# A change to a kernel

A Trainium2 kernel in Tile for eight cores. Each change is traced through the code before it is run; then its result is given, and at the end why.

## The inputs

From the reference program:

~~~python
D_MODEL = 1024
BATCH = 1
SEQ = 1024
DEPTH = 1
CTX_LEN = 256
GRID_W = 64
MIX_WIDTH = D_MODEL
POOL_WIDTH = MIX_WIDTH // 2
POOL_GROUPS = 4
POOL_GROUP_W = POOL_WIDTH // POOL_GROUPS
POOL_WINDOWS = (2, 4, 8, 16)
GLA_WIDTH = MIX_WIDTH - POOL_WIDTH
GLA_HEADS = 4
GLA_DV = GLA_WIDTH // GLA_HEADS
GLA_DK = GLA_DV // 2
GLA_QK = GLA_HEADS * GLA_DK
GATE_RANK = 16
GATE_NORM = 16.0
CHUNK = 32
N_EXPERTS = 16
N_GROUPS = 4
EXPERTS_PER_GROUP = N_EXPERTS // N_GROUPS
TOP_K = 2
D_EXPERT = D_MODEL // 2
MOE_BLOCK = 128
N_MOD = 6
EPS = 1e-6
IN_SPLITS = (POOL_WIDTH, POOL_WIDTH + GLA_QK, POOL_WIDTH + 2 * GLA_QK,
             POOL_WIDTH + 2 * GLA_QK + GLA_WIDTH, POOL_WIDTH + 2 * GLA_QK + 2 * GLA_WIDTH)
IN_WIDTH = IN_SPLITS[-1] + 2 * GATE_RANK
kernel_name = "hybrid_pool_gla_moe_prefix_dit"
_drawn_inputs = setup_float32
def setup_float32(seed: int = 0) -> dict:
    key = jax.random.key(0)
    ks = jax.random.split(key, 22)
    nrm = lambda kk, shape, scale: scale * jax.random.normal(kk, shape, jnp.float32)
    return {
        "x": nrm(ks[0], (BATCH, SEQ, D_MODEL), 1.0),
        "c": nrm(ks[1], (BATCH, D_MODEL), 1.0),
        "ctx": nrm(ks[2], (BATCH, CTX_LEN, D_MODEL), 1.0),
        "c_ctx": nrm(ks[3], (D_MODEL,), 1.0),
        "w_mod": nrm(ks[4], (DEPTH, D_MODEL, N_MOD * D_MODEL), 0.5 * D_MODEL ** -0.5),
        "b_mod": nrm(ks[5], (DEPTH, N_MOD * D_MODEL), 0.02),
        "norm1": 1.0 + nrm(ks[6], (DEPTH, D_MODEL), 0.05),
        "norm2": 1.0 + nrm(ks[7], (DEPTH, D_MODEL), 0.05),
        "w_in": nrm(ks[8], (DEPTH, D_MODEL, IN_WIDTH), D_MODEL ** -0.5),
        "w_gk2": nrm(ks[9], (DEPTH, 2, GATE_RANK, GLA_QK), GATE_RANK ** -0.5),
        "b_gk": nrm(ks[10], (DEPTH, 2, GLA_QK), 0.5),
        "w_pool": nrm(ks[11], (DEPTH, POOL_GROUPS, POOL_GROUP_W, POOL_GROUP_W), POOL_GROUP_W ** -0.5),
        "pool_scale": 1.0 + nrm(ks[12], (DEPTH, POOL_WIDTH), 0.1),
        "gla_gain": 1.0 + nrm(ks[13], (DEPTH, GLA_DV), 0.05),
        "w_out": nrm(ks[14], (DEPTH, MIX_WIDTH, D_MODEL), MIX_WIDTH ** -0.5),
        "w_router": nrm(ks[15], (D_MODEL, N_EXPERTS), D_MODEL ** -0.5),
        "router_bias": nrm(ks[16], (N_EXPERTS,), 0.01),
        "w1": nrm(ks[17], (DEPTH, N_EXPERTS, D_MODEL, D_EXPERT), D_MODEL ** -0.5),
        "w3": nrm(ks[18], (DEPTH, N_EXPERTS, D_MODEL, D_EXPERT), D_MODEL ** -0.5),
        "w2": nrm(ks[19], (DEPTH, N_EXPERTS, D_EXPERT, D_MODEL), D_EXPERT ** -0.5),
        "norm_f": 1.0 + nrm(ks[20], (D_MODEL,), 0.05),
    }
def setup_float32(seed=0):
    import zlib
    import numpy as np
    out = dict(_drawn_inputs(seed))
    spreads = {}
    factors = {'ctx': 4.025, 'c_ctx': 4.714, 'gla_gain': 3.256}
    for name, (base, spread) in spreads.items():
        noise = np.random.default_rng([zlib.crc32(name.encode()), seed]).standard_normal(out[name].shape)
        drawn = base * np.exp(spread * noise) if base else spread * noise
        out[name] = __import__('jax').numpy.asarray(drawn.astype(out[name].dtype))
    for name, factor in factors.items():
        out[name] = (out[name] * factor).astype(out[name].dtype)
    return out
def setup_inputs():
    return {k: jnp.asarray(v).astype(jnp.bfloat16) for k, v in setup_float32(0).items()}
~~~

## The kernel

This version passes the check below. Parts that the changes do not touch are left out, as marked.

~~~python
import numpy as np
import ml_dtypes
from concourse import mybir, bass
from concourse.libnrt import PhysicalAddress, get_dma_mask_from_physical, logical_to_physical_core_id
ALL = ("core_a", "core_b", "hbm")
GRP = [list(range(8))]
BF = mybir.dt.bfloat16
F32 = mybir.dt.float32
I32 = mybir.dt.int32
ENG = (mybir.EngineType.PE, mybir.EngineType.Activation, mybir.EngineType.DVE, mybir.EngineType.Pool, mybir.EngineType.SP)
OP = mybir.AluOpType
AF = mybir.ActivationFunctionType
AX = mybir.AxisListType
CAP = 40
GROUPS = ((0, 16), (16, 16), (32, 8))
NJ = len(GROUPS)
WINDOWS = (2, 4, 8, 16)
BIG = 1e30
def input_shard_spec():
    return {
        "x": (None, ALL, None),
        "ctx": (None, ALL, None),
        "c": (None, ALL),
        "c_ctx": (ALL,),
        "w_mod": (None, ALL, None),
    }
def _box(n, w):
    m = np.zeros((n, n))
    for i in range(n):
        lo, hi = max(i - w // 2, 0), min(i + w - w // 2, n)
        m[lo:hi, i] = 1.0 / (hi - lo)
    return m
def _tables():
    t = np.arange(128)
    s = t[:, None]
    i = t[None, :]
    ident = np.eye(128)
    kt = np.zeros((128, 2, 4, 128))
    qt = np.zeros((128, 2, 128))
# ... lines 40 to 50 left out
    iota = np.tile(1.0 + np.arange(CAP)[None, :], (128, 1)).astype(float)
    early = np.concatenate([ident, np.ones((128, 128))], 1)
    late = np.concatenate([
        kst.reshape(128, -1), kt.reshape(128, -1), qt.reshape(128, -1), mask.reshape(128, -1), iota], 1)
    rows = np.zeros((8, 128, 4, 8, 2))
    cols = np.zeros((128, 5, 128))
    p = np.arange(128)
    for g, w in enumerate(WINDOWS):
        rm, cm = _box(16, w), _box(64, w)
        for a in range(8):
# ... lines 61 to 67 left out
def kernel(tc, ins, outs):
    nc = tc.nc
    V, A, T, G, S = nc.vector, nc.scalar, nc.tensor, nc.gpsimd, nc.sync
# ... lines 71 to 76 left out
    def bc(ap, shape):
        return ap.to_broadcast(shape)
    def after(load, inst):
        tc.add_manual_dep(load.ins, inst.ins.name,
                          mybir.DependencyInfo(mybir.DependencyClass.Sync, mybir.DependencyReason.DATA),
                          reason="load issue order")
    with tc.sbuf_pool(name="rx", bufs=1) as rx, tc.sbuf_pool(name="sb", bufs=1) as sb, \
            tc.sbuf_pool(name="wk", bufs=1) as wk, tc.psum_pool(name="ps", bufs=8) as ps, tc.manual_schedule():
        def bank(shape, dt=F32, name="bank"):
            return ps.tile(shape, dt, tag="b", name=name)
        def warmup(n):
            w = bank([128, 256], name="wb")
            for _ in range(n):
                T.matmul(w[:], ident, early[:], start=True, stop=True)
        def sload(dst, src, eng=None):
            return (eng or S).dma_start(out=dst, in_=src)
        m1g = rx.tile([128, 8, 32], F32, name="m1g")
        m2g = rx.tile([128, 8, 32], F32, name="m2g")
        kvr = rx.tile([128, 8, 2, 2, 33], BF, name="kvr")
        snr = rx.tile([128, 8, 2, 32], BF, name="snr")
        ug = rx.tile([128, 8, 512], BF, name="ug")
        xrecv = [[rx.tile([128, 8, 4 * CAP], BF, name=f"xrecv{e}{i}") for i in range(2)] for e in range(2)]
        yrt = [[rx.tile([8 * n, 1024], BF, name=f"yrecv{i}{c0}") for c0, n in GROUPS] for i in range(2)]
        warm = sb.tile([1, 2], F32, name="warm")
        V.memset(warm[:], 0.0)
        def preload(func, src=None):
            A.activation(warm[:, 1:2], warm[:, 0:1] if src is None else src, func)
        preload(AF.Tanh)
        cp = sb.tile([2, 128], BF, name="cp")
        sload(cp[0:1, :], ins["c"][:, :])
        sload(cp[1:2, :], ins["c_ctx"][:].rearrange("(o p) -> o p", o=1), A)
        wm1 = sb.tile([128, 2048], BF, tag="wm1", name="wm1")
        sload(wm1[:], ins["w_mod"][0, :, 0:2048])
        early = sb.tile([128, 256], BF, name="early")
        sload(early[:], early_d[:, :], A)
        xt = sb.tile([128, 1024], BF, name="xt")
        sload(xt[:], ins["x"][0, :, :])
        ct = sb.tile([32, 1024], BF, name="ct")
        sload(ct[:], ins["ctx"][0, :, :], A)
        ident = early[:, 0:128]
        ones = early[:, 128:256]
        vp = sb.tile([69, 128], BF, name="vp")
        sload(vp[0:48, :], ins["b_mod"][0, :].rearrange("(a p) -> a p", p=128), G)
        sload(vp[48:56, :], ins["norm1"][0, :].rearrange("(a p) -> a p", p=128), G)
        winQK = sb.tile([128, 8, 512], BF, tag="W0", name="winQK")
        def load_win(lo, hi, tag, nm):
            t = winQK[:, :, lo - 512:hi - 512] if tag == "W0" else sb.tile([128, 8, hi - lo], BF, tag=tag, name="win" + nm)
            return t, sload(t[:], ins["w_in"][0, :, lo:hi].rearrange("(k p) f -> p k f", p=128))
# ... lines 125 to 128 left out
        w2g = sb.tile([33, 512], BF, name="w2g")
# ... lines 130 to 133 left out
        late = sb.tile([128, late_np.shape[1]], BF, name="late")
        KST = late[:, 0:256].rearrange("p (d f) -> p d f", d=2)
        KT = late[:, 256:1280].rearrange("p (d f) -> p d f", d=2)
        QT = late[:, 1280:1536].rearrange("p (d f) -> p d f", d=2)
        MASK = late[:, 1536:1792].rearrange("p (d f) -> p d f", d=2)
        TRI = KST[:, 1, :]
        IOTA = late[:, 1792:1792 + CAP]
        mhalf = sb.tile([128, 4], F32, name="mhalf")
        V.memset(mhalf[:], -0.5)
        onesf = sb.tile([128, 128], F32, name="onesf")
        V.memset(onesf[:], 1.0)
        ss = sb.tile([128, 1], F32, name="ss")
        ssc = sb.tile([32, 1], F32, name="ssc")
        rT = sb.tile([33, 160], BF, name="rT")
        V.memset(rT[32:33, :], 1.0)
        mone = sb.tile([128, 1], F32, name="mone")
        V.memset(mone[:], -1.0)
        rp = sb.tile([128, 8], F32, name="rp")
        V.memset(rp[:], -BIG)
        rpg = sb.tile([128, 8], F32, name="rpg")
        V.memset(rpg[:], -BIG)
        gsc = sb.tile([128, 8], F32, name="gsc")
        V.memset(gsc[:], -2.0 * BIG)
        ncap = sb.tile([1, 1], F32, name="ncap")
        V.memset(ncap[:], -float(CAP))
        gates = {}
        wm2 = sb.tile([128, 4096], BF, tag="wm2", name="wm2")
        rowt = sb.tile([128, 64], BF, name="rowt")
        colt = sb.tile([128, 5, 128], BF, name="colt")
        wpool = sb.tile([128, 4, 128], BF, name="wpool")
        wr = sb.tile([128, 8, 16], BF, name="wr")
        rbias = sb.tile([128, 16], BF, name="rbias")
        wouth = [sb.tile([128, 4, 1024], BF, tag=f"og{i}", name=f"wout{i}") for i in range(2)]
        normfb = sb.tile([128, 1024], BF, name="normfb")
# ... lines 168 to 186 left out
        with tc.collective(replica_groups=GRP, sems=9 + 2 * NJ,
# ... lines 188 to 190 left out
            def gather(dst, src_, pat, mode):
                r = free.pop(0)
                inc = cc.remote_dma_broadcast_einops(dst, src_, remote_sem=r, **{mode: pat})
                cc.wait_inc(r, inc, acquire=[dst])
            th0 = wk.tile([2, 128], F32, name="th0")
            A.activation(th0[:], cp[:], AF.Tanh, scale=0.5)
            preload(AF.Softplus, th0[0:1, 0:1])
            cs = wk.tile([2, 128], F32, name="cs")
            V.scalar_tensor_tensor(cs[:], th0[:], 1.0, cp[:], OP.add, OP.mult)
            csb = wk.tile([2, 128], BF, name="csb")
            V.tensor_scalar(csb[:], cs[:], 0.5, None, OP.mult)
            pc = bank([128, 2], F32)
            T.matmul(pc[:], csb[:], ident[0:2, 0:2], start=True, stop=True)
            cT = sb.tile([128, 2], BF, name="cT")
            cTi = V.tensor_copy(cT[:], pc[:])
            pm1 = bank([128, 16, 2])
            for c in range(16):
                T.matmul(pm1[:, c, :], wm1[:, c * 128:(c + 1) * 128], cT[:], start=True, stop=True)
            m1 = sb.tile([128, 32], F32, name="m1")
            m1i = V.tensor_copy(m1[:], pm1[:].rearrange("p a b -> p (a b)"))
            after(gates["m1"], cTi)
            gather(m1g[:], m1[:], "R p f -> S p R f", "repeat")
            def rstd_of(ss, n, width, nm):
                p = ss.shape[0]
                m = wk.tile([p, width], F32, name=nm + "_m")
                V.tensor_scalar(m[:], ss, 1.0 / n, 1e-6, OP.mult, OP.add)
                r = sb.tile([p, width], F32, name=nm)
                G.tensor_tensor(r[:], m[:], mhalf[0:p, 0:width], OP.pow)
                return r
            junk = wk.tile([128, 1024], BF, tag="junk", name="junk")
            A.activation(junk[:], xt[:], AF.Square, accum_out=ss[:, 0:1])
            rsx = rstd_of(ss[:, 0:1], 1024.0, 1, "rsx")
            junk2 = wk.tile([32, 1024], BF, tag="junk2", name="junk2")
            A.activation(junk2[:], ct[:], AF.Square, accum_out=ssc[:])
            rsc = rstd_of(ssc[:], 1024.0, 1, "rsc")
            xn = sb.tile([128, 1024], BF, tag="xn", name="xn")
            V.tensor_scalar(xn[:], xt[:], rsx[:, 0:1], None, OP.mult)
            pv = bank([128, 69], F32)
            T.matmul(pv[:], vp[:], ident[0:69, 0:69], start=True, stop=True)
            vT = sb.tile([128, 69], F32, name="vT")
            V.tensor_copy(vT[:], pv[:])
            bm, n1T, n2T, psT = vT[:, 0:48], vT[:, 48:56], vT[:, 56:64], vT[:, 64:68]
            gT5 = sb.tile([128, 1], F32, name="gT5")
            V.tensor_scalar(gT5[:], vT[:, 68:69], 0.5, None, OP.mult)
            cn = sb.tile([32, 1024], BF, tag="cn", name="cn")
            V.tensor_scalar(cn[:], ct[:], rsc[0:32, 0:1], None, OP.mult)
            warmup(10)
            px = [bank([128, 4, 128], BF, name=f"px{i}") for i in range(2)]
            pcx = bank([128, 8, 32], BF, name="pcx")
            for k in range(8):
                T.transpose(px[k % 2][:, k // 2, 0:128], xn[:, k * 128:(k + 1) * 128], ident)
            for k in range(8):
                T.transpose(pcx[:, k, :], cn[:, k * 128:(k + 1) * 128], ident[0:32, 0:32])
            pxr = bank([128, 8, 128], BF)
            for k in range(8):
                T.transpose(pxr[:, k, :], xt[:, k * 128:(k + 1) * 128], ident)
            warmup(4)
            m1r = wk.tile([128, 16, 2], F32, name="m1r")
            V.tensor_reduce(m1r[:].rearrange("p a b -> p (a b)"), m1g[:].rearrange("p r f -> p f r"), AX.X, OP.add)
            mA = sb.tile([128, 8, 2], F32, name="mA")
            mB = sb.tile([128, 8, 2], F32, name="mB")
            b1 = bc(bm[:, 0:16].rearrange("p (a o) -> p a o", o=1), [128, 16, 2])
            n1p = wk.tile([128, 8, 2], F32, name="n1p")
# ... lines 254 to 257 left out
            hcf = wk.tile([128, 8, 32], F32, tag="junk2", name="hcf")
            V.tensor_tensor(hcf[:], pcx[:], bc(mA[:, :, 1:2], [128, 8, 32]), OP.mult)
            hc_ = sb.tile([128, 8, 32], BF, name="hc_")
            G.tensor_tensor(hc_[:], hcf[:], bc(mB[:, :, 1:2], [128, 8, 32]), OP.add)
            hx = []
            for k in range(8):
                h = sb.tile([128, 128], BF, name=f"hx{k}")
# ... lines 265 to 270 left out
            xT = sb.tile([128, 8, 128], BF, name="xT")
            pr = bank([32, 160])
            for k in range(8):
                T.matmul(pr[:, 0:128], winR[:, k, :], hx[k][:], start=(k == 0), stop=(k == 7), skip_group_check=True)
            for k in range(8):
                T.matmul(pr[:, 128:160], winR[:, k, :], hc_[:, k, :], start=False, stop=(k == 7), skip_group_check=True)
            V.tensor_copy(rT[0:32, :], pr[:])
            V.tensor_copy(xT[:], pxr[:])
            negi = sb.tile([128, 128], BF, name="negi")
            V.tensor_scalar(negi[:], ident, -1.0, None, OP.mult)
            pkvc = bank([128, 6, 32])
            for m in range(2):
# ... lines 283 to 291 left out
            kvs = sb.tile([128, 8, 2, 2, 33], BF, name="kvs")
            kvw = kvs[:].rearrange("p (a q) x d c -> p x d a q c", a=2)
            spx = sb.tile([128, 512], BF, name="spx")
            spc = sb.tile([32, 512], BF, name="spc")
# ... lines 296 to 298 left out
            rowm = sb.tile([128, 64, 64], BF, tag="rowm", name="rowm")
            def rows_of(g):
                G.tensor_tensor(rowm[:, g * 16:g * 16 + 16, :], bc(colt[:, 4:5, 0:64], [128, 16, 64]),
                                bc(rowt[:, g * 16:g * 16 + 16].rearrange("p (a o) -> p a o", o=1), [128, 16, 64]), OP.mult)
# ... lines 303 to 305 left out
            vx = [sb.tile([128, 256], BF, name=f"vx{i}") for i in range(2)]
            pe = [bank([n, 2, 256], name=f"pe{n}") for n in (128, 32)]
            for x_, (sp, n) in enumerate(((spx, 128), (spc, 32))):
                for d in range(2):
                    T.matmul(pe[x_][:, d, :], KST[0:n, d, 0:n], sp[:, d * 256:(d + 1) * 256], start=True, stop=True)
            ptot = bank([128, 2, 4])
            for x_, (sp, n) in enumerate(((spx, 128), (spc, 32))):
                for c4 in range(4):
                    T.matmul(ptot[:, x_, c4:c4 + 1], sp[:, c4 * 128:(c4 + 1) * 128], ones[0:n, 0:1], start=True, stop=True)
            for m in range(4):
                for k in range(8):
                    T.matmul(pkvc[:, 2 + m, :], winV[:, k, m * 128:m * 128 + 128], hc_[:, k, :], start=(k == 0), stop=(k == 7))
            kvcT = sb.tile([128, 6, 32], BF, name="kvcT")
            eks = []
            for x_, n in enumerate((128, 32)):
                ek = wk.tile([n, 2, 256], BF, tag=("ea0", "ek1")[x_], name=f"ek{x_}")
# ... lines 322 to 326 left out
            khx = wk.tile([128, 2, 256], BF, tag="ea1", name="khx")
# ... lines 328 to 333 left out
            for m in range(6):
                T.transpose(pkt[:, m, :] if m < 2 else pvt[:, m - 2, :], kvcT[:, m, :], ident)
            vc = sb.tile([32, 512], BF, name="vc")
            khc = wk.tile([32, 2, 256], BF, tag="kh1", name="khc")
            V.tensor_copy(vx[0][:], pvx[0][:])
            A.copy(vc[:], pvt[:].rearrange("p a f -> p (a f)"))
            V.tensor_tensor(khc[:], eks[1][:], bc(pkt[:].rearrange("p (o a) f -> p o (a f)", o=1), [32, 2, 256]), OP.mult)
            def vsl(h):
                return vx[h // 2][:, (h % 2) * 128:(h % 2) * 128 + 128]
            def state(x_, a):
                pk = bank([128, 2, 128], name="pk")
                for d in range(2):
                    for par in range(2):
                        h = a * 2 + par
                        kh_ = (khx, khc)[x_]
                        T.matmul(pk[64 * par:64 * par + 64, d, :], kh_[:, d, h * 64:h * 64 + 64],
                                 vsl(h) if x_ == 0 else vc[:, h * 128:(h + 1) * 128], start=True, stop=True)
                dst = kvs[:, a * 4:a * 4 + 4, x_, :, 0:32].rearrange("p q d c -> p d q c")
                sr = pk[:].rearrange("p d (q c) -> p d q c", c=32)
                return V.tensor_copy(dst, sr) if a == 0 else A.copy(dst, sr)
            state(0, 0)
            for k in range(8):
# ... lines 356 to 363 left out
            for c4 in range(4):
# ... lines 365 to 370 left out
                ea = wk.tile([128, 4, 128], BF, name=f"ea{c4}")
                eb = wk.tile([128, 2, 128], BF, name=f"eb{c4}")
# ... lines 373 to 376 left out
            qkT = [sb.tile([128, 2, 128], BF, name=f"qkT{i}") for i in range(2)]
            qT, kT = qkT
            def qk(i):
                for m in range(2):
                    for k in range(8):
                        T.matmul(pqk[i][:, m, :], winQK[:, k, (2 * i + m) * 128:(2 * i + m) * 128 + 128], hx[k][:], start=(k == 0), stop=(k == 7))
                A.activation(qkT[i][:], pqk[i][:], AF.Copy, scale=(0.125, 1.0)[i])
# ... lines 384 to 387 left out
            u = sb.tile([128, 512], BF, name="u")
            A.copy(u[:], pu[:])
            qk(0)
            kts = [sb.tile([128, 4, 128], BF, tag=f"kt{c4}", name=f"kt{c4}") for c4 in range(4)]
            qts = [sb.tile([128, 2, 128], BF, name=f"qt{c4}") for c4 in range(4)]
            def key(c4, eng):
                eng.tensor_tensor(kts[c4][:], eas[c4][0][:], bc(kT[:, c4 % 2:c4 % 2 + 1, :], [128, 4, 128]), OP.mult)
# ... lines 395 to 397 left out
            af = sb.tile([128, 8, 4], F32, name="af")
            V.tensor_copy(af[:], kvr[:].rearrange("p r x d c -> p r (x d) c")[:, :, :, 32])
            sst_ = [[sb.tile([128, 32], F32, name=f"st{d}{i}") for i in range(2)] for d in range(2)]
            sns = sb.tile([128, 8, 2, 32], BF, name="sns")
            sf = sb.tile([128, 2, 8, 32], F32, name="sf")
            def chain_step(d, o, p_, a_, kv_):
                V.scalar_tensor_tensor(o, p_, a_, kv_, OP.mult, OP.add)
# ... lines 405 to 421 left out
            tick = sb.tile([1, 1], F32, name="tick")
# ... lines 423 to 430 left out
            thg = wk.tile([128, 512], F32, tag="f2k", name="thg")
            A.activation(thg[:], pg[:], AF.Tanh, scale=0.5)
            sTs = {}
            for d in range(2):
                for par in range(2):
# ... lines 436 to 441 left out
                    sT = sb.tile([128, 2, 128], BF, name=f"sT{d}{par}")
                    V.tensor_tensor(sT[:], pp[:], bc(MASK[:, d:d + 1, :], [128, 2, 128]), OP.mult)
                    sTs[d, par] = sT
            sg = wk.tile([128, 512], F32, tag="f2k2", name="sg")
            V.scalar_tensor_tensor(sg[:], thg[:], 1.0, pg[:], OP.add, OP.mult)
            po = [bank([128, 2, 128], name="po0"), bank([128, 2, 128], name="po1")]
            for par in range(2):
                for pair in range(2):
                    h = pair * 2 + par
                    for d in range(2):
                        T.matmul(po[par][:, pair, :], sTs[d, par][:, pair, :], vsl(h),
                                 start=(d == 0 and pair == 0), stop=False, skip_group_check=True)
            for par in range(2):
                for pair in range(2):
                    for d in range(2):
                        T.matmul(po[par][:, pair, :], qts[d * 2 + pair][64 * par:64 * par + 64, 1, :],
                                 snr[64 * par:64 * par + 64, pair * 4:pair * 4 + 4, d, :], start=False, stop=(d == 1), skip_group_check=True)
            sso = sb.tile([128, 4], F32, name="sso")
            for par in range(2):
                for pair in range(2):
                    jk = wk.tile([128, 128], BF, name="jk")
# ... lines 463 to 470 left out
            pr1 = sb.tile([128, 4, 128], BF, name="pr1")
            after(gates[1, 0], A.copy(pr1[:], ppool[:]))
            pm2 = bank([128, 32])
            for c in range(32):
                T.matmul(pm2[:, c:c + 1], wm2[:, c * 128:(c + 1) * 128], cT[:, 0:1], start=True, stop=True)
            m2 = sb.tile([128, 32], F32, name="m2")
            A.copy(m2[:], pm2[:])
            gather(m2g[:], m2[:], "R p f -> S p R f", "repeat")
            gl = sb.tile([128, 4, 128], BF, name="gl")
# ... lines 480 to 484 left out
            for g in range(4):
                T.matmul(pp2[:, g, :], u[:, g * 128:(g + 1) * 128], negi[:], start=True, stop=False)
                T.matmul(pp2[:, g, :], pr1[:, g, :], colt[:, g, :], start=False, stop=True)
            pl = sb.tile([128, 4, 128], BF, name="pl")
            V.tensor_copy(pl[:], pp2[:])
            mixP = sb.tile([128, 4, 128], BF, name="mixP")
            mixG = sb.tile([128, 4, 128], BF, name="mixG")
            pgl = bank([128, 4, 128], BF)
            for h in range(4):
                T.transpose(pgl[:, h, :], gl[:, h, :], ident)
            V.tensor_scalar(mixG[:], pgl[:], gT5[:, 0:1], None, OP.mult)
            pm = bank([128, 4, 128])
            for g in range(4):
                T.matmul(pm[:, g, :], wpool[:, g, :], pl[:, g, :], start=True, stop=True)
            V.tensor_tensor(mixP[:], pm[:], bc(psT.rearrange("p (a o) -> p a o", o=1), [128, 4, 128]), OP.mult)
            warmup(8)
            m2v = sb.tile([128, 32], F32, name="m2v")
            V.tensor_reduce(m2v[:], m2g[:].rearrange("p r f -> p f r"), AX.X, OP.add)
            G.tensor_tensor(m2v[:], m2v[:], bm[:, 16:48], OP.add)
            gx1, sx2, gx2 = m2v[:, 0:8], m2v[:, 8:16], m2v[:, 24:32]
            A2 = sb.tile([128, 8], F32, name="A2")
            G.tensor_tensor(A2[:], m2v[:, 16:24], n2T, OP.mult)
            G.tensor_tensor(A2[:], A2[:], n2T, OP.add)
            wr2 = sb.tile([128, 8, 16], F32, name="wr2")
            G.tensor_tensor(wr2[:], wr[:], bc(A2[:].rearrange("p (k o) -> p k o", o=1), [128, 8, 16]), OP.mult)
            lbt = wk.tile([128, 8, 16], F32, name="lbt")
            G.tensor_tensor(lbt[:], wr[:], bc(sx2.rearrange("p (k o) -> p k o", o=1), [128, 8, 16]), OP.mult)
            gd = wk.tile([128, 8, 128], BF, tag="junk", name="gd")
            G.tensor_tensor(gd[:], bc(ident.rearrange("p (o f) -> p o f", o=1), [128, 8, 128]),
                            bc(gx2.rearrange("p (k o) -> p k o", o=1), [128, 8, 128]), OP.mult)
            rb5 = sb.tile([128, 4, 4], F32, name="rb5")
            V.tensor_scalar(rb5[:].rearrange("p a b -> p (a b)"), rbias[:], 0.5, None, OP.add)
            py = [bank([128, 4, 128], name="py0"), bank([128, 4, 128], name="py1")]
            def project(half, cs):
                mx = (mixP, mixG)[half]
                for dch in range(8):
                    for c in cs:
                        T.matmul(py[dch // 4][:, dch % 4, :], wouth[half][:, c, dch * 128:(dch + 1) * 128], mx[:, c, :],
                                 start=(half == 0 and c == 0 and dch % 4 == 0), stop=(half == 1 and c == 3), skip_group_check=True)
            preload(AF.Silu, gl[0:1, 0, 0:1])
            w13s, w2s = [], []
            def load_expert(e, dsts, who):
                lds = [sload(t[:], ins[nm][0, bass.ds(who, 1), :, :].rearrange("o (k p) f -> p (o k) f", p=128))
                       for t, nm in zip(dsts, ("w1", "w3", "w2"))]
                return lds[0]
            def expert_tiles(e, nm):
                return [sb.tile([128, 8, 512], BF, tag=("W0", "W1", "W2", "W3")[2 * e + i], name=f"{nm}up{e}{i}") for i in range(2)] + \
                    [sb.tile([128, 4, 1024], BF, tag=("wm2", "rowm")[e], name=f"{nm}dn{e}")]
            def own_expert(e):
                t = expert_tiles(e, "own")
                w13s.extend(t[0:2])
                w2s.append(t[2])
                return load_expert(e, t, pid * 2 + e)
            own_expert(0)
            project(0, range(4))
            project(1, range(2))
            lbs = sb.tile([128, 16], F32, name="lbs")
            V.tensor_reduce(lbs[:], lbt[:].rearrange("p k e -> p e k"), AX.X, OP.add)
            plb = bank([128, 16])
            T.matmul(plb[:], onesf[:], lbs[:], start=True, stop=True)
            lb = sb.tile([128, 16], F32, name="lb")
            A.copy(lb[:], plb[:])
            project(1, range(2, 4))
            x2T = [wk.tile([128, 4, 128], F32, tag=("f2k", "f2k2")[i], name=f"x2T{i}") for i in range(2)]
            sq = [sb.tile([128, 4, 128], BF, tag="xn", name="sq0"), sb.tile([128, 4, 128], BF, tag="cn", name="sq1")]
            x2b = [sb.tile([128, 4, 128], BF, name=f"x2b{i}") for i in range(2)]
            for dch in range(8):
                V.scalar_tensor_tensor(x2T[dch // 4][:, dch % 4, :], py[dch // 4][:, dch % 4, :], gx1[:, dch:dch + 1], xT[:, dch, :], OP.mult, OP.add)
            A.activation(sq[0][:], x2T[0][:], AF.Square)
            for q in range(2):
                A.activation(sq[1][:, 2 * q:2 * q + 2, :], x2T[1][:, 2 * q:2 * q + 2, :], AF.Square)
            for hf in range(2):
                A.copy(x2b[hf][:], x2T[hf][:])
            plg = bank([128, 16])
            pss = bank([128, 1])
            def logits(ks):
                for k in ks:
                    T.matmul(plg[:], x2T[k // 4][:, k % 4, :], wr2[:, k, :], start=(k == 0), stop=(k == 7))
            def sums(ks):
                for k in ks:
                    T.matmul(pss[:], sq[k // 4][:, k % 4, :], ones[:, 0:1], start=(k == 0), stop=(k == 7))
            logits(range(4))
            sums(range(4))
            logits(range(4, 6))
            sums(range(4, 8))
            logits(range(6, 8))
            rs2 = rstd_of(pss[:], 1024.0, 1, "rs2")
            x2n = [sb.tile([128, 512], BF, name=f"x2n{i}") for i in range(2)]
            pxt = [bank([128, 512], BF, name=f"pxt{i}") for i in range(2)]
            for k in range(8):
                T.transpose(pxt[k // 4][:, (k % 4) * 128:(k % 4 + 1) * 128], x2b[k // 4][:, k % 4, :], ident)
            z = wk.tile([128, 16], F32, name="z")
            V.scalar_tensor_tensor(z[:], plg[:], rs2[:, 0:1], lb[:], OP.mult, OP.add)
            s0 = wk.tile([128, 4, 4], F32, name="s0")
            A.activation(s0[:].rearrange("p a b -> p (a b)"), z[:], AF.Tanh, scale=0.5)
            for hf in range(2):
                A.activation(x2n[hf][:], pxt[hf][:], AF.Copy, scale=rs2[:, 0:1])
            sbz = sb.tile([128, 4, 4], F32, name="sbz")
            V.scalar_tensor_tensor(sbz[:], s0[:], 0.5, rb5[:], OP.mult, OP.add)
            prs = wk.tile([128, 4, 6], F32, name="prs")
            V.tensor_tensor(prs[:, :, 0:3], sbz[:, :, 0:3], sbz[:, :, 1:4], OP.add)
            V.tensor_tensor(prs[:, :, 3:5], sbz[:, :, 0:2], sbz[:, :, 2:4], OP.add)
            V.tensor_tensor(prs[:, :, 5:6], sbz[:, :, 0:1], sbz[:, :, 3:4], OP.add)
            V.tensor_reduce(gsc[:, 0:4], prs[:], AX.X, OP.max)
            V.tensor_reduce(rpg[:, 0:1], prs[:], AX.XY, OP.max)
            gew = wk.tile([128, 8], F32, name="gew")
            V.match_replace(gew[:], rpg[:], gsc[:], BIG)
            gm = wk.tile([128, 4, 1], F32, name="gm")
            V.tensor_scalar(gm[:, :, 0], gew[:, 0:4], 0.5 * BIG, -BIG, OP.is_le, OP.mult)
            gs = wk.tile([128, 4, 1], F32, name="gs")
            V.tensor_scalar(gs[:, :, 0], gew[:, 0:4], 0.5 * BIG, None, OP.is_gt)
            v16 = wk.tile([128, 4, 4], F32, name="v16")
            V.tensor_tensor(v16[:], sbz[:], bc(gm[:], [128, 4, 4]), OP.add)
            m8 = wk.tile([128, 8], F32, name="m8")
            V.max(m8[:], v16[:].rearrange("p a b -> p (a b)"))
            V.tensor_copy(rp[:, 0:2], m8[:, 0:2])
            vr = wk.tile([128, 4, 4], F32, name="vr")
            V.match_replace(vr[:].rearrange("p a b -> p (a b)"), rp[:], v16[:].rearrange("p a b -> p (a b)"), BIG)
            sel = sb.tile([128, 4, 4], BF, name="sel")
            V.scalar_tensor_tensor(sel[:], vr[:], 0.5 * BIG, bc(gs[:], [128, 4, 4]), OP.is_gt, OP.mult)
            self_ = sel[:].rearrange("p a b -> p (a b)")
            warmup(16)
            ppos = bank([128, 16])
            T.matmul(ppos[:], TRI, self_, start=True, stop=True)
            pcnt = bank([1, 16])
            T.matmul(pcnt[:], ones[:, 0:1], self_, start=True, stop=True)
            posm = sb.tile([128, 16], BF, name="posm")
            V.scalar_tensor_tensor(posm[:], ppos[:], 1.0, self_, OP.add, OP.mult)
            P = [sb.tile([128, 8, CAP], BF, tag=f"kt{e}", name=f"P{e}") for e in range(2)]
            def slots(e):
                V.tensor_tensor(P[e][:], bc(IOTA.rearrange("p (o f) -> p o f", o=1), [128, 8, CAP]),
                                bc(posm[:].rearrange("p (r e o) -> p e r o", e=2, o=1)[:, e], [128, 8, CAP]), OP.is_equal)
            slots(0)
            s1_ = wk.tile([128, 16], F32, name="s1_")
            G.tensor_scalar(s1_[:], s0[:].rearrange("p a b -> p (a b)"), 0.5, 0.5, OP.mult, OP.add)
            wsel = sb.tile([128, 16], F32, name="wsel")
            G.tensor_tensor(wsel[:], s1_[:], self_, OP.mult)
            wsum = wk.tile([128, 1], F32, name="wsum")
            wjk = wk.tile([128, 16], BF, name="wjk")
            A.activation(wjk[:], wsel[:], AF.Copy, accum_out=wsum[:])
            wn = sb.tile([128, 16], BF, name="wn")
            wrec = wk.tile([128, 1], F32, name="wrec")
            G.tensor_tensor(wrec[:], wsum[:], mone[:], OP.pow)
            G.tensor_tensor(wn[:], wsel[:], bc(wrec[:], [128, 16]), OP.mult)
            cnti = sb.tile([1, 17], I32, name="cnti")
            over = wk.tile([1, 17], F32, name="over")
            A.copy(cnti[:, 0:16], pcnt[:])
            A.activation(over[:, 0:16], pcnt[:], AF.Relu, bias=ncap[:], accum_out=over[:, 16:17])
            A.copy(cnti[:, 16:17], over[:, 16:17])
            warmup(5)
            xsend = [[sb.tile([128, 8, 4 * CAP], BF, name=f"xsend{e}{i}") for i in range(2)] for e in range(2)]
            for e in range(2):
                for hf in range(2):
                    for kk in range(4):
                        k = hf * 4 + kk
                        pd = bank([128, 8, CAP])
                        T.matmul(pd[:].rearrange("p a b -> p (a b)"), x2n[hf][:, kk * 128:(kk + 1) * 128],
                                 P[e][:].rearrange("p e f -> p (e f)"), start=True, stop=True)
                        dst = xsend[e][hf][:, :, kk * CAP:(kk + 1) * CAP]
                        if k % 2 == 0:
                            V.tensor_scalar(dst, pd[:], A2[:, k:k + 1], sx2[:, k:k + 1], OP.mult, OP.add)
                        else:
                            xi = A.activation(dst, pd[:], AF.Identity, bias=sx2[:, k:k + 1], scale=A2[:, k:k + 1])
                    if e == 0 and hf == 0:
                        slots(1)
                    gather(xrecv[e][hf][:], xsend[e][hf][:], "R p S f -> S p R f", "rearrange")
            gx2b = sb.tile([128, 1024], BF, tag="wm1", name="gx2b")
            for hf in range(2):
                pgb = bank([128, 512])
                T.matmul(pgb[:], ones, gd[:, hf * 4:hf * 4 + 4, :].rearrange("p a f -> p (a f)"), start=True, stop=True)
                A.copy(gx2b[:, hf * 512:(hf + 1) * 512], pgb[:])
            warmup(12)
            after(own_expert(1), xi)
            sload(normfb[:], ins["norm_f"][:].rearrange("(o e) -> o e", o=1).to_broadcast([128, 1024]))
            Pw = []
            for e_ in range(2):
                for j, (c0, n) in enumerate(GROUPS):
                    pw = sb.tile([128, 8, n], BF, name=f"Pw{e_}{j}")
                    V.tensor_tensor(pw[:], P[e_][:, :, c0:c0 + n],
                                    bc(wn[:].rearrange("p (r e a) -> p e r a", e=2, a=1)[:, e_], [128, 8, n]), OP.mult)
                    Pw.append(pw)
            PTt = sb.tile([128, 2, NJ, 128], BF, name="PTt")
            PT = [PTt[0:8 * n, e_, j, :] for e_ in range(2) for j, (c0, n) in enumerate(GROUPS)]
            og = [sb.tile([128, 8, 512], BF, tag=f"og{i}", name=f"og{i}") for i in range(2)]
            for i in range(2):
                G.memset(og[i][:], 0.0)
            for e in range(2):
                xe = [xrecv[e][hf][:].rearrange("p r (k c) -> p k r c", k=4) for hf in range(2)]
                hTt = [sb.tile([128, 4, 8, n], BF, name=f"hTt{e}{c0}") for c0, n in GROUPS]
                hb = {}
                def up(hc, ks):
                    if hc not in hb:
                        hb[hc] = (bank([128, 8, CAP], name="p1"), bank([128, 8, CAP], name="p3"))
                    for i in range(2):
                        for k in ks:
                            T.matmul(hb[hc][i][:], w13s[2 * e + i][:, k, hc * 128:(hc + 1) * 128], xe[k // 4][:, k % 4],
                                     start=(k == 0), stop=(k == 7))
                ahead = 3 if e == 0 else 0
                for hc in range(ahead):
                    up(hc, range(4))
                if e == 0:
                    ppt = bank([128, 2, NJ, 128], BF, name="ppt")
                    for e_ in range(2):
                        for j, (c0, n) in enumerate(GROUPS):
                            T.transpose(ppt[0:8 * n, e_, j, :], Pw[e_ * NJ + j][:].rearrange("p r a -> p (r a)"), ident)
                    A.copy(PTt[:, :, 0:2, :], ppt[:, :, 0:2, :])
                    A.copy(PTt[0:64, :, 2, :], ppt[0:64, :, 2, :])
                for hc in range(4):
                    up(hc, range(4 if hc < ahead else 0, 8))
                    p1, p3 = hb[hc]
                    s1 = wk.tile([128, 8, CAP], BF, name=f"s1{hc % 2}")
                    A.activation(s1[:], p1[:], AF.Silu)
                    for j, (c0, n) in enumerate(GROUPS):
                        V.tensor_tensor(hTt[j][:, hc], s1[:, :, c0:c0 + n], p3[:, :, c0:c0 + n], OP.mult)
                for j, (c0, n) in enumerate(GROUPS):
                    ysend = sb.tile([8 * n, 1024], BF, tag=f"ys{j}", name=f"ysend{e}{j}")
                    for hf in range(2):
                        pyy = bank([8 * n, 512])
                        for hc in range(4):
                            T.matmul(pyy[:], hTt[j][:, hc].rearrange("p r a -> p (r a)"), w2s[e][:, hc, hf * 512:(hf + 1) * 512], start=(hc == 0), stop=(hc == 3))
                        V.tensor_tensor(ysend[:, hf * 512:(hf + 1) * 512], pyy[:], gx2b[0:8 * n, hf * 512:(hf + 1) * 512], OP.mult)
                    gather(yrt[e][j][:], ysend[:], "R (S a) f -> S (R a) f", "rearrange")
            p3s = [bank([128, 512], name="p3a"), bank([128, 512], name="p3b")]
            def back(e, j):
                for hf in range(2):
                    T.matmul(p3s[hf][:], PT[e * NJ + j], yrt[e][j][:, hf * 512:(hf + 1) * 512],
                             start=(e == 0 and j == 0), stop=(e == 1 and j == NJ - 1), skip_group_check=True)
            for e in range(2):
                for j in range(NJ - e):
                    back(e, j)
            ov = nc.values_load(cnti[0:1, 16:17], engines=ENG, min_val=0, max_val=2048)
            with tc.If(ov > 0):
                ovw = wk.tile([128, 16], F32, name="ovw")
                bk = [bank([128, 512], name=f"bk{i}") for i in range(4)]
                V.scalar_tensor_tensor(ovw[:], posm[:], float(CAP), wn[:], OP.is_gt, OP.mult)
                xo = sb.tile([128, 8, 128], BF, tag="xn", name="xo")
                for k in range(8):
                    pt = bk[k % 4][:, 0:128]
                    T.matmul(pt, x2n[k // 4][:, (k % 4) * 128:(k % 4 + 1) * 128], ident, start=True, stop=True)
                    V.tensor_scalar(xo[:, k, :], pt, A2[:, k:k + 1], sx2[:, k:k + 1], OP.mult, OP.add)
                with tc.For_i(0, 16, 1) as ei:
                    ce = nc.values_load(cnti[0:1, bass.ds(ei, 1)], engines=ENG, min_val=0, max_val=128)
                    with tc.If(ce > CAP):
                        far = expert_tiles(1, "far")
                        load_expert(1, far, ei)
                        colb = wk.tile([128, 128], BF, tag="jk", name="colb")
                        V.tensor_scalar(colb[:], ones, ovw[:, bass.ds(ei, 1)], None, OP.mult)
                        prow = bk[2][:, 0:128]
                        T.matmul(prow, colb[:], ident, start=True, stop=True)
                        row = sb.tile([128, 128], F32, tag="rows", name="row")
                        V.tensor_copy(row[:], prow)
                        ho = sb.tile([128, 4, 128], BF, tag="cn", name="ho")
                        for hc in range(4):
                            q1, q3 = (bk[i][:, 0:128] for i in range(2))
                            for q_, w_ in ((q1, far[0]), (q3, far[1])):
                                for k in range(8):
                                    T.matmul(q_, w_[:, k, hc * 128:(hc + 1) * 128], xo[:, k, :], start=(k == 0), stop=(k == 7))
                            so = wk.tile([128, 128], F32, tag="so", name="so")
                            A.activation(so[:], q1, AF.Silu)
                            V.tensor_tensor(so[:], so[:], row[:], OP.mult)
                            V.tensor_tensor(ho[:, hc, :], so[:], q3, OP.mult)
                        for dch in range(8):
                            qy = bk[2 + dch % 2][:, 0:128]
                            for hc in range(4):
                                T.matmul(qy, far[2][:, hc, dch * 128:(dch + 1) * 128], ho[:, hc, :], start=(hc == 0), stop=(hc == 3))
                            xd = x2T[dch // 4][:, dch % 4, :]
                            V.scalar_tensor_tensor(xd, qy, gx2[:, dch:dch + 1], xd, OP.mult, OP.add)
                for hf in range(2):
                    A.copy(x2b[hf][:], x2T[hf][:])
        with tc.collective(replica_groups=GRP, shared_outs=[og[0][:], og[1][:]], sems=2, stream="fin") as cc:
            ssf = sb.tile([128, 2], F32, name="ssf")
            pn = [wk.tile([128, 512], F32, tag="f2k", name="pn0"), wk.tile([128, 512], F32, tag="f2k2", name="pn1")]
            for hf in range(2):
                for k in range(4):
                    T.matmul(p3s[hf][:, k * 128:(k + 1) * 128], x2b[hf][:, k, :], ident, start=False, stop=False, skip_group_check=True)
            back(1, NJ - 1)
            for hf in range(2):
                jf = wk.tile([128, 512], BF, tag=("junk", "junk2")[hf], name=f"jf{hf}")
                A.activation(jf[:], p3s[hf][:], AF.Square, accum_out=ssf[:, hf:hf + 1])
                V.tensor_tensor(pn[1 - hf][:], p3s[1 - hf][:], normfb[:, (1 - hf) * 512:(2 - hf) * 512], OP.mult)
            sst = sb.tile([128, 1], F32, name="sst")
            V.tensor_tensor(sst[:], ssf[:, 0:1], ssf[:, 1:2], OP.add)
            rsf = rstd_of(sst[:], 1024.0, 1, "rsf")
            ot = [sb.tile([128, 512], BF, name=f"ot{i}") for i in range(2)]
            V.tensor_scalar(ot[0][:], pn[0][:], rsf[:, 0:1], None, OP.mult)
            A.activation(ot[1][:], pn[1][:], AF.Copy, scale=rsf[:, 0:1])
            for arm in tc.SwitchCoreId([mybir.EngineType.Pool]):
                rank = arm.logical % 8
                base = arm.logical - rank
                def phys(q):
                    return logical_to_physical_core_id(base + q, arm.node_id_4)
                me = int(arm) % 128
                if rank == 0:
                    cc.wait_entry_barrier(synchronizes=[])
                    n = sum(bin(get_dma_mask_from_physical(phys(q), me)).count("1") for q in range(1, 8))
                    for i in range(2):
                        cc.wait_inc(cc.sems[i], n, acquire=[og[i][:]], expected_ns=1500)
                else:
                    pa = PhysicalAddress.from_phys(phys(0), node_id=arm.node_id_4)
                    for i in range(2):
                        cc.remote_dma(og[i][:, rank, :], ot[i][:], remote_sem=cc.sems[i], pid=pa.pnc, routing_id=pa.rid,
                                      dma_engine_mask=get_dma_mask_from_physical(me, phys(0)))
        ov = out[0, :, :].rearrange("(r p) f -> p r f", p=128)
        for i, eng in enumerate((S, A)):
            eng.dma_start(out=ov[:, 0, i * 512:(i + 1) * 512], in_=ot[i][:])
        for i, eng in enumerate((S, A)):
            eng.dma_start(out=ov[:, 1:8, i * 512:(i + 1) * 512], in_=og[i][:, 1:8, :])
~~~

## The check

Each version is built for the chip and then run in the instruction-level simulator with its race detector on. The run must end, and the outputs must be finite and agree with the reference within bounds. A version can fail by a data race, a semaphore race, a deadlock, NaN or inf, wrong values, a read of memory that it has not written, or a refusal by the build. The simulator fills memory that was never written with NaN and refuses most reads of bytes that still belong to an earlier tile. Tile gives a tile its slot at its first write; tiles of one tag take their slots in the order in which the code first writes them, while other ready work may be reordered; a deadlock over slots is found when the kernel is built.

## Change 1, to the kernel above

~~~diff
--- before.py
+++ after.py
@@ -648,12 +648,6 @@
                     if e == 0 and hf == 0:
                         slots(1)
                     gather(xrecv[e][hf][:], xsend[e][hf][:], "R p S f -> S p R f", "rearrange")
-            gx2b = sb.tile([128, 1024], BF, tag="wm1", name="gx2b")
-            for hf in range(2):
-                pgb = bank([128, 512])
-                T.matmul(pgb[:], ones, gd[:, hf * 4:hf * 4 + 4, :].rearrange("p a f -> p (a f)"), start=True, stop=True)
-                A.copy(gx2b[:, hf * 512:(hf + 1) * 512], pgb[:])
-            warmup(12)
             after(own_expert(1), xi)
             sload(normfb[:], ins["norm_f"][:].rearrange("(o e) -> o e", o=1).to_broadcast([128, 1024]))
             Pw = []
@@ -665,6 +659,10 @@
                     Pw.append(pw)
             PTt = sb.tile([128, 2, NJ, 128], BF, name="PTt")
             PT = [PTt[0:8 * n, e_, j, :] for e_ in range(2) for j, (c0, n) in enumerate(GROUPS)]
+            p3s = [bank([128, 512], name="p3a"), bank([128, 512], name="p3b")]
+            for hf in range(2):
+                for k in range(4):
+                    T.matmul(p3s[hf][:, k * 128:(k + 1) * 128], x2b[hf][:, k, :], ident, start=(k == 0), stop=False, skip_group_check=True)
             og = [sb.tile([128, 8, 512], BF, tag=f"og{i}", name=f"og{i}") for i in range(2)]
             for i in range(2):
                 G.memset(og[i][:], 0.0)
@@ -682,15 +680,20 @@
                 ahead = 3 if e == 0 else 0
                 for hc in range(ahead):
                     up(hc, range(4))
-                if e == 0:
-                    ppt = bank([128, 2, NJ, 128], BF, name="ppt")
-                    for e_ in range(2):
-                        for j, (c0, n) in enumerate(GROUPS):
-                            T.transpose(ppt[0:8 * n, e_, j, :], Pw[e_ * NJ + j][:].rearrange("p r a -> p (r a)"), ident)
-                    A.copy(PTt[:, :, 0:2, :], ppt[:, :, 0:2, :])
-                    A.copy(PTt[0:64, :, 2, :], ppt[0:64, :, 2, :])
                 for hc in range(4):
                     up(hc, range(4 if hc < ahead else 0, 8))
+                    if e == 0 and hc == 1:
+                        ppt = bank([128, 2, NJ, 128], BF, name="ppt")
+                        for e_ in range(2):
+                            for j, (c0, n) in enumerate(GROUPS):
+                                T.transpose(ppt[0:8 * n, e_, j, :], Pw[e_ * NJ + j][:].rearrange("p r a -> p (r a)"), ident)
+                        A.copy(PTt[:, :, 0:2, :], ppt[:, :, 0:2, :])
+                        A.copy(PTt[0:64, :, 2, :], ppt[0:64, :, 2, :])
+                        gx2b = sb.tile([128, 1024], BF, tag="wm1", name="gx2b")
+                        for hf in range(2):
+                            pgb = bank([128, 512])
+                            T.matmul(pgb[:], ones, gd[:, hf * 4:hf * 4 + 4, :].rearrange("p a f -> p (a f)"), start=True, stop=True)
+                            A.copy(gx2b[:, hf * 512:(hf + 1) * 512], pgb[:])
                     p1, p3 = hb[hc]
                     s1 = wk.tile([128, 8, CAP], BF, name=f"s1{hc % 2}")
                     A.activation(s1[:], p1[:], AF.Silu)
@@ -704,11 +707,10 @@
                             T.matmul(pyy[:], hTt[j][:, hc].rearrange("p r a -> p (r a)"), w2s[e][:, hc, hf * 512:(hf + 1) * 512], start=(hc == 0), stop=(hc == 3))
                         V.tensor_tensor(ysend[:, hf * 512:(hf + 1) * 512], pyy[:], gx2b[0:8 * n, hf * 512:(hf + 1) * 512], OP.mult)
                     gather(yrt[e][j][:], ysend[:], "R (S a) f -> S (R a) f", "rearrange")
-            p3s = [bank([128, 512], name="p3a"), bank([128, 512], name="p3b")]
             def back(e, j):
                 for hf in range(2):
                     T.matmul(p3s[hf][:], PT[e * NJ + j], yrt[e][j][:, hf * 512:(hf + 1) * 512],
-                             start=(e == 0 and j == 0), stop=(e == 1 and j == NJ - 1), skip_group_check=True)
+                             start=False, stop=(e == 1 and j == NJ - 1), skip_group_check=True)
             for e in range(2):
                 for j in range(NJ - e):
                     back(e, j)
@@ -722,6 +724,8 @@
                     pt = bk[k % 4][:, 0:128]
                     T.matmul(pt, x2n[k // 4][:, (k % 4) * 128:(k % 4 + 1) * 128], ident, start=True, stop=True)
                     V.tensor_scalar(xo[:, k, :], pt, A2[:, k:k + 1], sx2[:, k:k + 1], OP.mult, OP.add)
+                for hf in range(2):
+                    V.memset(x2T[hf][:], 0.0)
                 with tc.For_i(0, 16, 1) as ei:
                     ce = nc.values_load(cnti[0:1, bass.ds(ei, 1)], engines=ENG, min_val=0, max_val=128)
                     with tc.If(ce > CAP):
@@ -751,12 +755,12 @@
                             V.scalar_tensor_tensor(xd, qy, gx2[:, dch:dch + 1], xd, OP.mult, OP.add)
                 for hf in range(2):
                     A.copy(x2b[hf][:], x2T[hf][:])
+                for hf in range(2):
+                    for k in range(4):
+                        T.matmul(p3s[hf][:, k * 128:(k + 1) * 128], x2b[hf][:, k, :], ident, start=False, stop=False, skip_group_check=True)
         with tc.collective(replica_groups=GRP, shared_outs=[og[0][:], og[1][:]], sems=2, stream="fin") as cc:
             ssf = sb.tile([128, 2], F32, name="ssf")
             pn = [wk.tile([128, 512], F32, tag="f2k", name="pn0"), wk.tile([128, 512], F32, tag="f2k2", name="pn1")]
-            for hf in range(2):
-                for k in range(4):
-                    T.matmul(p3s[hf][:, k * 128:(k + 1) * 128], x2b[hf][:, k, :], ident, start=False, stop=False, skip_group_check=True)
             back(1, NJ - 1)
             for hf in range(2):
                 jf = wk.tile([128, 512], BF, tag=("junk", "junk2")[hf], name=f"jf{hf}")
~~~

### Trace

1. The diff, hunk by hunk.
 - Hunk 1 removes the early `gx2b` (tag `wm1`), its two `pgb` banks, its copies, and `warmup(12)`.
 - Hunk 2 allocates `p3s` before `og` and writes `x2b` through `ident` into it, with `start=(k == 0)`.
 - Hunk 3 moves `ppt`, the `PTt` copies and the `gx2b` block into the loop at `e == 0 and hc == 1`, after `up(1, ...)`.
 - Hunk 4 drops the late `p3s` allocation; `back` takes `start=False`.
 - Hunk 5 zeroes both `x2T` halves inside the overflow `If`.
 - Hunk 6 adds eight matmuls of `x2b` into `p3s` at the end of the `If`, and removes those in the final collective.

2. Hunk 1: what orderings leave with the removed block? It held T matmuls reading `ones` and `gd`, ACT copies and a warmup into a scratch bank. No `gather`, `wait_inc` or `after` is among them. `own_expert(1)` hangs on `xi`, set in the odd-`k` arm of the `xsend` loop. The name `gx2b` must now exist before the first `ysend`. That read follows the whole `for hc in range(4)` loop of e=0, so the write at hc=1 precedes it; e=1 reuses the same Python name. Nothing reads it in between.

3. Do the tags of the moved tiles still hold the right data? `gx2b` uses `wm1`, whose earlier tile is the first modulation weight, read last by the `pm1` matmuls. In the printed code nothing else takes `wm1`. `gd` uses `junk` in `wk`; its reads now come later. The next printed `junk` tile is `jf0` in the final collective, written after the expert loops. `own_expert(1)` takes W2, W3 and `rowm`, none of these. So both are alive when read.

4. Hunk 2: who writes `x2b` before the new read? `A.copy(x2b[hf][:], x2T[hf][:])` runs before the logits, and the `pxt` transposes already read it. Each matmul has a 128x128 bf16 stationary operand and a 128x128 moving `ident`, with fp32 output into 128 columns: legal. The product is `x2b.T`, tokens on partitions, the same expression that stood at the end.

5. Written bits in `p3s`. For hf=0, k=0 has `start=True`, columns 0:128, 128 partitions. The Trainium skill's PSUM page says such a matmul clears the bits of the whole 2 KiB bank over the quadrants it writes, then sets its own columns. k=1 (128:256), k=2 and k=3 (384:512) have `start=False`; their bits are clear, so they overwrite. After k=3 all 512 columns are set. hf=1 is another bank with its own k=0. Matmuls run in program order on TensorE, so k=0 is first. `back(0,0)` with `start=False` then finds every bit set and adds. No later `start=True` targets these banks, since two live tiles never share one. The sum is complete.

6. PSUM occupancy, eight banks of one tag. Does the longer life of `p3s` starve the loop? Before it, the `pd` tiles are each read by one DVE or ACT instruction and free again. `p3s` takes 2. For e=0, `ahead` is 3: `up(0)`, `up(1)`, `up(2)` take 2 each, 6 in all, total 8. `up(0, 4..8)` adds no bank. At hc=0 ACT reads p1 for Silu and DVE reads p1's result and p3 into `hTt`; that pair is then free: 6 live. At hc=1, `up(1, 4..8)` adds none. `ppt` takes one, 7; `pgb` for hf=0 takes one, 8. `pgb` for hf=1 needs a free bank.

7. Can that third request block for ever? The holders are `p3s`(2), pair 1 (2), pair 2 (2), `ppt` and the first `pgb`. Pair 1 is freed by Silu of hc=1, which stands after the `gx2b` copies on ACT, so waiting on it would be circular. `ppt`, however, is freed by the two `PTt` copies and the first `pgb` by its `A.copy`, all earlier on ACT than the copy of the second `pgb`. Slots come from a free pool, so either bank serves. ACT order is Silu(0), PTt, PTt, gx2b half 0, gx2b half 1, Silu(1): each needs only earlier PE work. The cycle does not form.

8. And the request of `ppt` itself? It waits at most for DVE's three `hTt` products of hc=0, which need Silu(0), which needs `up(0)` on PE: all ahead of the transposes. DVE before that does the `Pw` products, which need only `P` and `wn`. Holding banks in the `hb` dictionary is no obstacle: release follows a tile's accessors.

9. Remaining trips. hc=2 allocates nothing. hc=3 calls `up(3, range(0, 8))` for 2 banks; by then `ppt`, both `pgb` and pair 1 are finished or finishing on ACT and DVE, while `p3s` plus pair 2 hold 4. The `pyy` tiles need one at a time out of six. For e=1 `ahead` is 0, so each hc takes 2 of six. In the `If`, `bk` takes 4 beside `p3s`, 6 in all.

10. `PTt` is first read by `back(0,0)`, after both expert loops. `ppt` is [128, 2, 3, 128] bf16, 1536 bytes, one bank; group j=2 writes and copies only partitions 0:64, and `PT` reads 0:64 there. `Pw` is written before the loop. Unit-step even bf16 transposes land in place.

11. Hunks 5 and 6: is the overflow arithmetic right? The residual is already in `p3s`. `x2T` is set to zero by DVE after its printed uses (`x2b` copies, `sq`, logits). The loop then forms `xd = qy*gx2 + xd`, so `x2T` holds only the extra expert terms; ACT copies them to `x2b`, and PE adds them with `start=False`. The residual is counted once on both paths. If no expert exceeds CAP inside the loop, the added value is zero, not stale data.

12. Hazards there: ACT overwriting `x2b` after PE's early reads, DVE memset after ACT's and PE's reads of `x2T`, and PE reading `x2b` after ACT. All are on tiles whose dependences Tile tracks, and the `If` is scheduled as one unit. `pn0`/`pn1` take `f2k`/`f2k2` after `x2T`; its last accessor sits inside the `If`, on the same copy as before the change. Memset on fp32 SBUF is legal.

13. Bank conflict on `p3s`? Only TensorE touches it until the Square and the `pn` product in the final block. Those follow `back(1, NJ - 1)`, and Tile serializes two engines on one bank. The cross-core `gather` calls, their order and `free.pop` count are unchanged. Lines left out touch none of these names as far as the printed code shows.

14. Weighing: no fault was found. The riskiest new access is the second `pgb` bank at full occupancy of eight, closed by the earlier `A.copy(PTt...)` and `A.copy(gx2b...)`, which free banks ahead of it on ACT. Second is the one-time `start=(k == 0)`, closed by the whole-bank clear and program order. The forecast is that the version passes; a slot deadlock at build would be the likeliest alternative.

Verdict before the run: it passes the check (chance of passing: 88 in 100).

### Result

The version passed the check.

## Why change 1 passed

A near version deadlocked:

~~~text
concourse.bass_interp.DeadlockException: Deadlock detected!
Tile bank_1215 (needed by I-1216, InstMatmult from kernel.py::695) is waiting for a slot of tag 'b' of pool 'ps' (bufs=8); all of that tag's slots are held by p1_1176, p1_1186, p1_1196, p3_1177, p3_1187, p3_1197, p3a_1159, p3b_1160.
If the tiles on a line above must be live at the same time, raise bufs= for their tag or give some of them another tag.
Core 0, ins I-1217, InstTensorCopy from kernel.py::696 deadlocked waiting for instruction I-1216, InstMatmult from kernel.py::695 to complete in instruction I-1217
[cut]
~~~

From that version to this one:

~~~diff
--- before.py
+++ after.py
@@ -690,9 +690,9 @@
                         A.copy(PTt[:, :, 0:2, :], ppt[:, :, 0:2, :])
                         A.copy(PTt[0:64, :, 2, :], ppt[0:64, :, 2, :])
-                    gx2b = sb.tile([128, 1024], BF, tag="wm1", name="gx2b")
-                    for hf in range(2):
-                        pgb = bank([128, 512])
-                        T.matmul(pgb[:], ones, gd[:, hf * 4:hf * 4 + 4, :].rearrange("p a f -> p (a f)"), start=True, stop=True)
-                        A.copy(gx2b[:, hf * 512:(hf + 1) * 512], pgb[:])
+                        gx2b = sb.tile([128, 1024], BF, tag="wm1", name="gx2b")
+                        for hf in range(2):
+                            pgb = bank([128, 512])
+                            T.matmul(pgb[:], ones, gd[:, hf * 4:hf * 4 + 4, :].rearrange("p a f -> p (a f)"), start=True, stop=True)
+                            A.copy(gx2b[:, hf * 512:(hf + 1) * 512], pgb[:])
                     p1, p3 = hb[hc]
                     s1 = wk.tile([128, 8, CAP], BF, name=f"s1{hc % 2}")
~~~

The change fills all eight PSUM slots of tag `b`, and the place most easily broken is where the moved `pgb` tiles are first written. From the new early `p3s` on, two banks stay held. `for hc in range(ahead)` with `ahead = 3` takes three `p1`/`p3` pairs: six more, all eight.

In the near version the `gx2b` block stands outside `if e == 0 and hc == 1:`, so it also runs at `hc == 0`. There the first `pgb` is asked for before `A.activation(s1[:], p1[:], AF.Silu)` and the `hTt` products that would free pair 0. The message lists exactly those eight holders: `p3a_1159`, `p3b_1160` and three `p1`/`p3` pairs. The matmul I-1216 waits for a slot, and the copy I-1217 waits for I-1216; in the code the Silu that reads pair 0 is written after that copy, on the same engine.

In this version the guard `if e == 0 and hc == 1:` covers the block. Pair 0's readers are issued before it, so six slots are held. `ppt` and the first `pgb` make eight; the second `pgb` can take `ppt`'s slot, whose readers, the `PTt` copies, are issued earlier. The rule, that a slot is given at first write and returns after the tile's accessors, comes from the Tile rules; the message shows a first write waiting for such a slot.

On a chip. No chip run of this version is shown, and a pass in the simulator leaves that open.

The trace in hindsight. The forecast was right. Steps 6 to 8 decided it: the recount gives 2 + 6 = 8 after `ahead`, 6 at the block in `hc == 1`, 7 with `ppt`, 8 with the first `pgb`, and earlier copies free a slot for the second. The pass settles the doubt of step 7 and the one-start accumulation of step 5, on the simulator's terms.

The "by then" count of step 9 holds: `p3s` plus pair 2 are 4, pair 3 makes 6. Step 13 rests on left-out lines for its last sentence. Step 11's overflow path: not run as far as the printed result shows.

To carry over. When a change makes PSUM tiles live earlier and moves other tiles of the same tag into a loop, count the held slots at each new first write, and check that a holder's last reader is issued before that write on every trip, including the first.
